# Decoder layer with differential attention, state-space branch and routed experts

A Trainium2 kernel in raw Bass, and a series of changes to it. Each change is traced through the code, then its result is given.

The kernel runs one decoder layer in three consecutive blocks, each giving SP, PE, ScalarE, VectorE and Pool a program of its own. The first block loops over `HEADS` steps of projections, differential attention and a chunked state-space branch. The second block projects both branches back, merges them through sigmoid gates over `KT` passes, normalises, routes tokens and scatters their row indices and weights into slots. The third block runs one body per expert and per overflow block: Pool gathers 96 rows, PE, VectorE and ScalarE compute a clamped SwiGLU, and Pool scatters the weighted rows into `out` with an add. Order comes from semaphores: `Signal.at` turns a step and a count into a threshold, and `Chain.link` waits on an engine's own previous instruction.

## The inputs

The reference program's inputs, by name, type and shape:

~~~text
x: float32 [1, 512, 1024]
g_mix: float32 [1, 1024]
w_in: float32 [1, 1024, 11296]
q_norm_g: float32 [1, 64]
k_norm_g: float32 [1, 64]
lambda_q1: float32 [1, 64]
lambda_k1: float32 [1, 64]
lambda_q2: float32 [1, 64]
lambda_k2: float32 [1, 64]
attn_sub_g: float32 [1, 128]
rel_bias: float32 [32, 8]
w_attn_o: float32 [1, 1024, 1024]
conv_w: float32 [1, 4, 4096]
conv_b: float32 [1, 4096]
dt_bias: float32 [1, 32]
a_log: float32 [1, 32]
d_skip: float32 [1, 32]
ssm_norm_g: float32 [1, 2048]
w_ssm_o: float32 [1, 2048, 1024]
w_out: float32 [1, 1024, 1024]
g_ffn: float32 [1, 1024]
w_router: float32 [1, 1024, 32]
b_router: float32 [1, 32]
w1: float32 [1, 32, 1024, 2048]
b1: float32 [1, 32, 2048]
w2: float32 [1, 32, 1024, 1024]
b2: float32 [1, 32, 1024]
~~~

## The kernel

This version passes the check below. Parts that the changes do not touch are left out, as marked.

~~~python
import math
from contextlib import ExitStack
import numpy as np
import concourse.bass as bass
from concourse import mybir
F32 = mybir.dt.float32
I32 = mybir.dt.int32
U32 = mybir.dt.uint32
ALU = mybir.AluOpType
ACT = mybir.ActivationFunctionType
AX = mybir.AxisListType.X
P = 128
D = 1024
T = 512
KT = D // P
NT = T // P
HEADS = 8
HD = 64
HPG = 4
SSM_H = 32
GW = 256
VZ = P + GW
CHT = 8
NPAR = 22
E = 32
TOPK = 4
CAP = 96
MAXQ = (T - 1) // CAP
NOV = (T * TOPK) // CAP
NB = E + NOV + 1
ROWS = T + CAP
RMS_EPS = 1e-6
SSM_EPS = 1e-5
LAMBDA_INIT = 0.8 - 0.6 * math.exp(0.0)
SWIGLU_LIMIT = 7.0
SWIGLU_ALPHA = 1.702
NEG = -1e30
GL = 384
SMALL = {}
# ... lines 40 to 44 left out
N_SMALL = _o
CONST = {}
_o = 0
for _n, _w in (("ident", P), ("tri", P), ("after", P), ("ones", P), ("block", P),
               ("iota_e", E), ("iota_b", NOV + 1)):
    CONST[_n] = (_o, _w)
    _o += _w
N_CONST = _o
class Signal:
    def __init__(self, sem, per_step=1, unit=1):
        self.sem, self.per_step, self.unit = sem, per_step, unit
    def at(self, step, k):
        return step * (self.per_step * self.unit) + k * self.unit
class Chain:
    def __init__(self, sem, per_step=0):
        self.sem, self.per_step, self.base, self.n = sem, per_step, 0, 0
        self.eng = self.step = None
    def start(self, eng, step=None):
        self.eng, self.step, self.n = eng, step, 0
    def link(self, ins):
        self.n += 1
        ins.then_inc(self.sem, 1)
        at = self.base + self.n
        self.eng.wait_ge(self.sem, at if self.step is None else self.step * self.per_step + at)
    def end(self, steps=1):
        if self.step is not None:
            assert self.n == self.per_step, ("links per step", self.n, self.per_step)
        self.base += self.n * steps
        self.n = 0
class Arena:
    def __init__(self, tensor, size):
        self.t, self.size, self.at = tensor, size, 0
    def reset(self, at=0):
        self.at = at
    def take(self, *shape):
        n = int(np.prod(shape))
        assert self.at + n <= self.size, ("arena", self.at + n, self.size)
        v = self.t[:, self.at:self.at + n]
        self.at += n
        if len(shape) == 2:
            v = v.rearrange("p (a b) -> p a b", a=shape[0])
        elif len(shape) == 3:
            v = v.rearrange("p (a b c) -> p a b c", a=shape[0], b=shape[1])
        return v
def apart(eng, sem):
    eng.wait_ge(sem, 80)
def bcast_inner(ap, n):
    return ap.unsqueeze(2).to_broadcast([ap.shape[0], ap.shape[1], n])
def bcast_mid(ap, n):
    return ap.unsqueeze(1).to_broadcast([ap.shape[0], n, ap.shape[1]])
DVE_LINKS, ACT_LINKS, MOE_LINKS = 40, 21, 17
def decoder_layer(nc, x, small, consts, onehot_rows, gffn, rel_bias, par, w_mix, w_vz, w_dt, w_o, w_out, w_rt, w1, w2, b12,
                  tok_ids, pads, out):
    with ExitStack() as ctx:
        def sb(name, shape, dt=F32):
            return ctx.enter_context(nc.sbuf_tensor(name, shape, dt))
        def sem(name):
            return ctx.enter_context(nc.semaphore(name))
        def sig(name, per_step=1, unit=1):
            return Signal(sem(name), per_step, unit)
        h2_rows = nc.dram_tensor("h2_rows", (ROWS, D), F32, kind="Internal").ap()
        dist_rows = nc.dram_tensor("dist_rows", (HEADS, GL), F32, kind="Internal").ap()
        bias_rows = nc.dram_tensor("bias_rows", (HEADS, P, 2 * P), F32, kind="Internal").ap()
        slot_rows = nc.dram_tensor("slot_rows", (CAP * NB, 2), I32, kind="Internal").ap()
        bank = [ctx.enter_context(nc.psum_tensor(f"bank{b}", [P, 512], F32)) for b in range(8)]
# ... lines 110 to 116 left out
        def sm(name):
            o, w = SMALL[name]
            return smalls[:, o:o + w]
        def cn(name, a=0, n=None):
            o, w = CONST[name]
            return cst[:, o + a:o + (w if n is None else a + n)]
# ... lines 123 to 142 left out
        L = aux_mem.take(2, T)
# ... lines 144 to 239 left out
        mi = sb("mi", [P, NT, 8], U32)
        desti = sb("desti", [P, NT * TOPK], I32)
        pay = sb("pay", [P, NT * TOPK, 2], I32)
        slots = sb("slots", [CAP, NB, 2], I32)
        ovexp_i = sb("ovexp_i", [P, NOV + 2], I32)
        ex = Arena(keep, 8192)
        xg, xT, actT = ex.take(D), ex.take(KT, CAP), ex.take(KT, CAP)
        g_buf, u_buf, s_buf = ex.take(2, CAP), ex.take(2, CAP), ex.take(2, CAP)
        yT, y_rows, b12_sb, b_cur = ex.take(KT, CAP), ex.take(D), ex.take(E * 24), ex.take(24)
        spare = sb("spare", [CAP, 3])
        spare_used = [sig("spare_used0"), sig("spare_used1")]
        g_idx, s_idx = sb("g_idx", [CAP, 1], I32), sb("s_idx", [CAP, 1], I32)
        w_cur = sb("w_cur", [CAP, 1])
        b12_in, spare_ready = sem("b12_in"), sem("spare_ready")
        x_rows = x.rearrange("a s d -> (a s) d")
        with nc.Block() as block:
            MIX_ORDER = (1, 2, 3, 4, 5, 6, 11, 12)
            @block.sync
            def _(sp):
                sp.dma_start(cst[:], consts).then_inc(consts_in, 16)
                sp.dma_start(smalls[:], small).then_inc(consts_in, 16)
                xin = wm_sb.rearrange("p a b c -> p (a b c)")
                for t in range(NT):
                    sp.dma_start(xin[:, t * D:(t + 1) * D], x_rows[t * P:(t + 1) * P, :]).then_inc(x_in[t], 16)
                sp.dma_start(dT.rearrange("p a b -> p (a b)")[:, 0:KT * SSM_H], w_dt).then_inc(wdt_in, 16)
                sp.dma_start(par_sb[:], par).then_inc(consts_in, 16)
                sp.dma_start(conv.rearrange("p a b -> p (a b)")[0:32, 0:HEADS], rel_bias).then_inc(consts_in, 16)
                sp.dma_start(conv[0:32, 2, 0:GL], onehot_rows).then_inc(consts_in, 16)
                sp.dma_start(wvz_sb.rearrange("p a b -> p (a b)"), w_vz[0]).then_inc(wvz_in.sem, 16)
                sp.wait_ge(dist_read, 1)
                sp.dma_start(dist_rows, conv[0:HEADS, 1, 0:GL]).then_inc(dist_out, 16)
                sp.wait_ge(dist_out, 16)
                sp.dma_start(bias_rows, toeplitz(dist_rows)).then_inc(dist_out, 16)
                sp.wait_ge(dist_out, 32)
                sp.wait_ge(hT_banks, 2 * NT)
                for n in range(CHT):
                    sp.dma_start(wm_sb[:, n].rearrange("p a b -> p (a b)"), w_mix[0, :, n]).then_inc(
                        w_in_sig[n].sem, 16)
                sp.dma_start(biasT[:], bias_rows[0]).then_inc(bias_in.sem, 16)
                with sp.Fori(0, HEADS - 1) as i:
                    for n in range(6):
                        sp.wait_ge(proj_done.sem, proj_done.at(i, MIX_ORDER[n]))
                        sp.dma_start(wm_sb[:, n].rearrange("p a b -> p (a b)"),
                                     w_mix[bass.ds(i + 1, 1), :, n].rearrange("a p n -> (a p) n")).then_inc(
                            w_in_sig[n].sem, 16)
                    sp.wait_ge(proj_done.sem, proj_done.at(i, 10))
                    sp.dma_start(wvz_sb.rearrange("p a b -> p (a b)"),
                                 w_vz[bass.ds(i + 1, 1)].rearrange("a p n -> (a p) n")).then_inc(wvz_in.sem, 16)
                    sp.wait_ge(logits_ready.sem, logits_ready.at(i, 4))
                    sp.dma_start(biasT[:], bias_rows[bass.ds(i + 1, 1)].rearrange("a p n -> (a p) n")).then_inc(bias_in.sem, 16)
                    for n in (6, 7):
                        sp.wait_ge(proj_done.sem, proj_done.at(i, MIX_ORDER[n]))
                        sp.dma_start(wm_sb[:, n].rearrange("p a b -> p (a b)"),
                                     w_mix[bass.ds(i + 1, 1), :, n].rearrange("a p n -> (a p) n")).then_inc(
                            w_in_sig[n].sem, 16)
                sp.wait_ge(m0_read.sem, m0_read.at(HEADS, 0))
                sp.wait_ge(m1_read.sem, m1_read.at(HEADS, 0))
                for n in range(3):
                    sp.dma_start(wo_sb[:, n].rearrange("p a b -> p (a b)"), w_o[0, :, n]).then_inc(wo_in[n].sem, 16)
                sp.dma_start(wout_sb.rearrange("p k n -> p (k n)"), w_out).then_inc(wout_in, 16)
                sp.dma_start(gffn_sb, gffn).then_inc(gffn_in, 16)
                sp.dma_start(wrt_sb.rearrange("p a b -> p (a b)"), w_rt).then_inc(wrt_in, 16)
                for t in range(2):
                    sp.dma_start(xr_sb[:, t], x_rows[t * P:(t + 1) * P, :]).then_inc(xr_in[t], 16)
                sp.dma_start(slot_rows.rearrange("(s b) c -> s (b c)", s=CAP), pads).then_inc(pads_out, 16)
                sp.dma_start(pay[:].rearrange("p a b -> p (a b)"), tok_ids).then_inc(wrt_in, 16)
                for j in range(6):
                    sp.dma_start(w1_sb[:, j], w1[0, j]).then_inc(w1_in[j].sem, 16)
            @block.gpsimd
            def _(pool):
                pool.wait_ge(decays_ready, 3)
                with pool.Fori(0, HEADS) as i:
                    h4 = i * HPG
                    def heads(table, u):
                        return table[:, u, bass.ds(h4, HPG)]
                    def make_am(u):
                        pool.wait_ge(seg_ready.sem, seg_ready.at(i, u))
                        pool.tensor_tensor(am, bcast_mid(tri, HPG), bcast_inner(heads(a_all, u), P),
                                           ALU.mult).then_inc(am_ready.sem, 1)
                    def make_xs(u):
                        pool.wait_ge(m0_read.sem, m0_read.at(i, u + 1))
                        pool.wait_ge(m1_ready.sem, m1_ready.at(i, min(2 * u, 6)))
                        pool.wait_ge(ydiag_ready.sem, ydiag_ready.at(i, u))
                        pool.wait_ge(y_read.sem, y_read.at(i, u))
                        xv = xb[:, u, 0:GW].rearrange("p (h c) -> p h c", h=HPG)
                        for dst, src in ((xdt, heads(dtv, u)), (xw, heads(wend, u))):
                            pool.tensor_tensor(dst.rearrange("p (h c) -> p h c", h=HPG), xv,
                                               bcast_inner(src, HD), ALU.mult)
                        dsk = SMALL["d_skip"][0]
                        pool.tensor_tensor(xd.rearrange("p (h c) -> p h c", h=HPG), xv,
                                           bcast_inner(smalls[:, bass.ds(h4 + dsk, HPG)], HD),
                                           ALU.mult).then_inc(xs_ready.sem, 1)
                    for u in range(NT):
                        make_am(u)
                        make_xs(u)
            @block.scalar
            def _(act):
                ch = act_step
                ch.start(act)
                act.preload_act_table_set("natural_log_exp_and_others")
                xin = wm_sb.rearrange("p a b c -> p (a b c)")
                act.wait_ge(consts_in, 80)
                act.wait_ge(lam_ready, 1)
                for t in range(NT):
                    xt = xin[:, t * D:(t + 1) * D]
                    act.wait_ge(x_in[t], 16)
                    ch.link(act.activation(sqx, xt, ACT.Square, accum_out=st[:, t:t + 1]))
                    ch.link(act.activation(st[:, t:t + 1], st[:, t:t + 1], ACT.Ln, bias=eps[:, 0:1], scale=1.0 / D))
                    ch.link(act.activation(st[:, t:t + 1], st[:, t:t + 1], ACT.Exp, scale=-0.5))
                    act.activation(xt, xt, ACT.Copy, scale=st[:, t:t + 1]).then_inc(h_ready, 1)
                act.wait_ge(lam_ready, 2)
                ch.link(act.activation(lam_t[:, HD:HD + 2], lam_t[:, HD:HD + 2], ACT.Exp))
# ... lines 352 to 358 left out
                act.activation(wend[:], cum[:, 1], ACT.Exp)
                act.activation(eaend[:], cum[:, 2], ACT.Exp).then_inc(decays_ready, 1)
                ch.end()
                ch = act_loop
                with act.Fori(0, HEADS) as i:
                    ch.start(act, i)
                    def tap(n):
                        act.wait_ge(proj_done.sem, proj_done.at(i, n + 1))
                        act.wait_ge(m0_ready.sem, m0_ready.at(i, 0))
                        apart(act, consts_in)
                        p0 = i * NPAR
                        act.activation(conv[:, n], proj_b[n % 2][:], ACT.Identity,
                                       scale=par_sb[:, bass.ds(p0 + (4 * n + 3), 1)],
                                       bias=par_sb[:, bass.ds(p0 + (16 + n), 1)]).then_inc(taps_ready.sem, 1)
                    def silu(n):
                        act.wait_ge(conv_ready.sem, conv_ready.at(i, n + 1))
                        act.activation(conv[:, n], conv[:, n], ACT.Silu).then_inc(silu_ready.sem, 1)
                    def squares(n):
                        act.wait_ge(proj_done.sem, proj_done.at(i, 5 + n))
                        act.wait_ge(scores_ready.sem, scores_ready.at(i, 0))
                        act.wait_ge(m1_read.sem, m1_read.at(i, 0))
                        ch.link(act.activation(qk[:, n], proj_b[n][:], ACT.Copy))
                        act.activation(sq[:, n], proj_b[n][:], ACT.Square).then_inc(proj_read.sem, 1)
                    def root(n):
                        act.wait_ge(sums_ready.sem, sums_ready.at(i, n + 1))
                        ch.link(act.activation(sq[:, n], s_b[n][:], ACT.Ln, bias=eps[:, 0:1], scale=1.0 / HD))
                        act.activation(sq[:, n], sq[:, n], ACT.Exp, scale=-0.5).then_inc(root_ready.sem, 1)
                    def take_vz(t):
                        act.wait_ge(proj_done.sem, proj_done.at(i, 7 + t))
                        if t:
                            act.wait_ge(z_ready.sem, z_ready.at(i, t))
                        else:
                            act.wait_ge(m1_ready.sem, m1_ready.at(i, 0))
                            act.wait_ge(y_ready.sem, y_ready.at(i, 0))
                        ch.link(act.activation(vz[:, t], proj_b[t % 2][:, 0:VZ], ACT.Copy))
                        act.activation(ez, proj_b[t % 2][:, P:VZ], ACT.Exp, scale=-1.0).then_inc(proj_read.sem, 1)
# ... lines 395 to 398 left out
                    def make_decay(u):
                        act.wait_ge(seg_ready.sem, seg_ready.at(i, u + 1))
                        act.wait_ge(mix_ready.sem, mix_ready.at(i, u))
                        act.activation(decay.rearrange("p a b -> p (a b)"), seg_b[:], ACT.Exp).then_inc(
                            decay_ready.sem, 1)
                    def softmax_exp(u):
                        n = (u + 1) * P
                        act.wait_ge(max_ready.sem, max_ready.at(i, u + 1))
                        for m in range(2):
                            ins = act.activation(L[:, m, 0:n], L[:, m, 0:n], ACT.Exp, bias=st[:, 8 + m:9 + m],
                                                 accum_out=st[:, 10 + m:11 + m])
                        ins.then_inc(exp_ready.sem, 1)
                    def take_diff(u, k):
                        act.wait_ge(m0_ready.sem, m0_ready.at(i, k))
                        act.wait_ge(m1_ready.sem, m1_ready.at(i, 0))
                        src = m0_b[:, 0:(u + 1) * P].rearrange("p (a b) -> p a b", a=u + 1)
                        act.activation(dT[:, 0:u + 1, u * P:(u + 1) * P], src, ACT.Copy).then_inc(m0_read.sem, 1)
                    def norm_y(u, k):
                        act.wait_ge(y_ready.sem, y_ready.at(i, u + 1))
                        act.wait_ge(m0_ready.sem, m0_ready.at(i, k))
                        ch.link(act.activation(yn[:], ybuf, ACT.Square, accum_out=st[:, 16:17]))
                        ch.link(act.activation(st[:, 16:17], st[:, 16:17], ACT.Ln, bias=eps[:, 1:2], scale=1.0 / GW))
                        ch.link(act.activation(st[:, 16:17], st[:, 16:17], ACT.Exp, scale=-0.5))
                        act.activation(yn[:], ybuf, ACT.Copy, scale=st[:, 16:17]).then_inc(yn_ready.sem, 1)
                    def take_y(u, k):
                        act.wait_ge(m0_ready.sem, m0_ready.at(i, k))
                        apart(act, consts_in)
                        for j in range(2):
                            dst = ssmT[:, bass.ds(i * 2 + j, 1), u * P:(u + 1) * P].rearrange("p a b -> p (a b)")
                            ins = act.activation(dst, m0_b[:, j * P:(j + 1) * P], ACT.Copy,
                                                 scale=par_sb[:, bass.ds(i * NPAR + (20 + j), 1)])
                        ins.then_inc(m0_read.sem, 1)
                    def take_gate(n):
                        act.wait_ge(proj_done.sem, proj_done.at(i, 11 + n))
                        apart(act, consts_in)
                        dst = gateT[:, n, bass.ds(i, 1), :].rearrange("p a b -> p (a b)")
                        act.activation(dst, proj_b[n][:], ACT.Copy).then_inc(proj_read.sem, 1)
                    tap(0)
                    tap(1)
                    silu(0)
                    tap(2)
                    silu(1)
                    tap(3)
                    silu(2)
# ... lines 443 to 473 left out
                    norm_y(3, 11)
                    act.wait_ge(m1_ready.sem, m1_ready.at(i, 8))
                    act.activation(sq[:, 0], m1_b[:], ACT.Square).then_inc(osq_ready.sem, 1)
                    take_gate(1)
                    act.wait_ge(osum_ready.sem, osum_ready.at(i, 1))
                    ch.link(act.activation(sq[:, 1], s_b[0][:], ACT.Ln, bias=eps[:, 0:1], scale=1.0 / P))
                    act.activation(sq[:, 1], sq[:, 1], ACT.Exp, scale=-0.5).then_inc(oroot_ready.sem, 1)
                    take_y(3, 12)
                ch.end(HEADS)
                act.wait_ge(proj_read.sem, proj_read.at(HEADS, 0))
                with act.Fori(0, KT) as i:
                    act.activation(gateT[:, 0, bass.ds(i, 1), :].rearrange("p a b -> p (a b)"),
                                   gateT[:, 0, bass.ds(i, 1), :].rearrange("p a b -> p (a b)"), ACT.Sigmoid)
                    act.activation(gateT[:, 1, bass.ds(i, 1), :].rearrange("p a b -> p (a b)"),
                                   gateT[:, 1, bass.ds(i, 1), :].rearrange("p a b -> p (a b)"),
                                   ACT.Sigmoid).then_inc(sigm_ready, 1)
            @block.vector
            def _(dve):
                ch = dve_step
                ch.start(dve)
                dve.memset(eps[:, 0:1], RMS_EPS)
                ch.link(dve.memset(eps[:, 1:2], SSM_EPS))
                dve.wait_ge(consts_in, 80)
                ch.link(dve.tensor_scalar(sm("qg"), sm("qg"), HD ** -0.5, None, ALU.mult))
                dve.tensor_scalar(sm("subg"), sm("subg"), 1.0 - LAMBDA_INIT, None, ALU.mult).then_inc(lam_ready, 1)
                ch.link(dve.tensor_tensor_reduce(lam_t[:, 0:HD], sm("lq1"), sm("lk1"), 1.0, 0.0, ALU.mult, ALU.add,
                                                 lam_t[:, HD:HD + 1]))
                dve.tensor_tensor_reduce(lam_t[:, 0:HD], sm("lq2"), sm("lk2"), 1.0, 0.0, ALU.mult, ALU.add,
# ... lines 502 to 529 left out
                with dve.Fori(0, HEADS) as i:
# ... lines 531 to 639 left out
                    make_diff(3, 8)
                    make_y(3)
                    dve.wait_ge(oroot_ready.sem, oroot_ready.at(i, 1))
                    dve.scalar_tensor_tensor(out=attnT[:, bass.ds(i, 1), :].rearrange("p a b -> p (a b)"),
                                             in0=m1_b[:], scalar=sm("subg"), in1=sq[:, 1], op0=ALU.mult,
                                             op1=ALU.mult).then_inc(m1_read.sem, 1)
                ch.end(HEADS)
            @block.tensor
            def _(pe):
                pe.wait_ge(consts_in, 80)
                rb = conv.rearrange("p a b -> p (a b)")[0:32, 0:HEADS]
                pe.matmul(s_b[0][0:HEADS, 0:GL], rb, conv[0:32, 2, 0:GL], start=True, stop=True)
                pe.matmul(s_b[1][:, 0:HEADS], conv[0:32, 2, 0:1].to_broadcast([32, P]), rb,
                          start=True, stop=True).then_inc(dist_ready, 1)
                xin = wm_sb.rearrange("p a b c -> p (a b c)")
                for b in range(2 * NT):
                    t, half = b // 2, b % 2
                    pe.wait_ge(h_ready, t + 1)
                    if b >= 2:
# ... lines 659 to 812 left out
        with nc.Block() as block:
            out_rows = out
            @block.sync
            def _(sp):
                with sp.Fori(0, KT - 1) as i:
                    sp.wait_ge(attn_out_ready.sem, attn_out_ready.at(i, 1))
                    for n in range(3):
                        if n == 1:
                            sp.wait_ge(ssm_out_ready.sem, ssm_out_ready.at(i, 1))
                        sp.dma_start(wo_sb[:, n].rearrange("p a b -> p (a b)"),
                                     w_o[bass.ds(i + 1, 1), :, n].rearrange("a p n -> (a p) n")).then_inc(
                            wo_in[n].sem, 16)
                sp.wait_ge(zero_ready, 1)
                sp.dma_start(h2_rows[T:ROWS, :], zero_rows(zeros)).then_inc(pads_out, 16)
                sp.dma_start(out_rows[T:ROWS, :], zero_rows(zeros)).then_inc(pads_out, 16)
                sp.wait_ge(pads_out, 48)
                for t in range(NT):
                    rows = slice(t * P, (t + 1) * P)
                    sp.wait_ge(x1_ready, 2 * (t + 1))
                    if t < 2:
                        sp.dma_start(xr_sb[:, t], x_rows[(t + 2) * P:(t + 3) * P, :]).then_inc(
                            xr_in[t + 2], 16)
                    sp.dma_start(out_rows[rows, :], x1_buf[:, t % 2]).then_inc(x1_out, 16)
                    sp.wait_ge(h2_ready, t + 1)
                    sp.dma_start(h2_rows[rows, :], h2_buf[:, t % 2]).then_inc(h2_out, 16)
                    sp.wait_ge(x1_out, 16 * (t + 1))
                    sp.wait_ge(h2_out, 16 * (t + 1))
                sp.wait_ge(res_ready, 2 * NT)
                for k in range(8):
                    sp.dma_start(w2_sb[:, k], w2[0, k]).then_inc(w2_in[k].sem, 16)
                sp.wait_ge(logit_ready, NT)
                for j in (6, 7):
                    sp.dma_start(w1_sb[:, j], w1[0, j]).then_inc(w1_in[j].sem, 16)
                sp.dma_start(b12_sb, b12).then_inc(b12_in, 16)
                sp.wait_ge(slots_out, 16 * NT * TOPK)
                sp.dma_start(slots[:].rearrange("s b c -> s (b c)"),
                             slot_rows.rearrange("(s b) c -> s (b c)", s=CAP)).then_inc(slots_in, 16)
# ... lines 850 to 905 left out
            def _(act):
                ch = act_step
                ch.start(act)
                act.preload_act_table_set("natural_log_exp_and_others")
                for t in range(NT):
                    act.wait_ge(x1_ready, 2 * (t + 1))
                    if t >= 2:
                        act.wait_ge(h2_out, 16 * (t - 1))
                        act.wait_ge(h2T_ready, 2 * (t - 1))
                    else:
                        act.wait_ge(merged_ready.sem, merged_ready.at(KT, 0))
                    h2 = h2_buf[:, t % 2]
                    ch.link(act.activation(h2, x1_buf[:, t % 2], ACT.Square, accum_out=st[:, 20:21]))
                    ch.link(act.activation(st[:, 20:21], st[:, 20:21], ACT.Ln, bias=eps[:, 0:1], scale=1.0 / D))
                    ch.link(act.activation(st[:, 20:21], st[:, 20:21], ACT.Exp, scale=-0.5))
                    act.activation(h2, x1_buf[:, t % 2], ACT.Copy, scale=st[:, 20:21]).then_inc(x1n_ready, 1)
                    for half in range(2):
                        act.wait_ge(h2T_ready, 2 * t + half + 1)
                        if t:
                            act.wait_ge(logit_ready, t)
                        act.activation(h2T[:, 4 * half:4 * half + 4],
                                       bank[4 + half][:].rearrange("p (a b) -> p a b", a=4),
                                       ACT.Copy).then_inc(h2T_read, 1)
                act.wait_ge(rt_exp, 1)
                act.activation(wgt, wgt, ACT.Exp).then_inc(rt_exp, 1)
                ch.end()
            @block.vector
            def _(dve):
                with dve.Fori(0, KT) as i:
                    g0 = gateT[:, 0, bass.ds(i, 1), :].rearrange("p a b -> p (a b)")
                    g1 = gateT[:, 1, bass.ds(i, 1), :].rearrange("p a b -> p (a b)")
                    dve.wait_ge(attn_out_ready.sem, attn_out_ready.at(i, 1))
                    dve.wait_ge(merged_ready.sem, merged_ready.at(i, 0))
                    dve.tensor_tensor(L[:, 0], bank[0][:], g0, ALU.mult).then_inc(attn_out_read.sem, 1)
                    dve.wait_ge(ssm_out_ready.sem, ssm_out_ready.at(i, 1))
                    dve.tensor_tensor(L[:, 1], bank[1][:], g1, ALU.mult).then_inc(ssm_out_read.sem, 1)
                    dve.wait_ge(attn_out_read.sem, attn_out_read.at(i, 1))
                    dve.wait_ge(ssm_out_read.sem, ssm_out_read.at(i, 1))
                    dve.tensor_tensor(g0, L[:, 0], L[:, 1], ALU.add).then_inc(merged_ready.sem, 1)
                dve.memset(zeros, 0.0).then_inc(zero_ready, 1)
                ch = dve_step
                ch.start(dve)
# ... lines 948 to 1027 left out
            def _(pool):
                pool.wait_ge(dest_ready, 1)
                pool.wait_ge(pads_out, 48)
                for n in range(NT * TOPK):
                    pool.indirect_dma_start(slot_rows, bass.IndirectOffsetOnAxis(ap=desti[:, n:n + 1], axis=0),
                                            pay[:, n, :], None).then_inc(slots_out, 16)
                pool.wait_ge(slots_out, 16 * NT * TOPK)
        with nc.Block() as block:
            def blocks(eng, body):
                many = eng.value_load(ovexp_i[0:1, NOV + 1:NOV + 2], min_val=0, max_val=NOV)
                with eng.Fori(0, E) as b:
                    body(b, b)
                with eng.Fori(0, NOV) as o:
                    with eng.If(o < many):
                        body(o + E, o)
            @block.sync
            def _(sp):
                sp.wait_ge(dest_ready, 2)
                many = sp.value_load(ovexp_i[0:1, NOV + 1:NOV + 2], min_val=0, max_val=NOV)
                def load(b, e):
                    for j in range(8):
                        sp.wait_ge(gu_ready.sem, gu_ready.at(b, j + 1))
                        sp.dma_start(w1_sb[:, j], w1[bass.ds(e, 1), j].rearrange("a p n -> (a p) n")).then_inc(
                            w1_in[j].sem, 16)
                    for k in range(8):
                        sp.wait_ge(w2_used.sem, w2_used.at(b, k + 1))
                        sp.dma_start(w2_sb[:, k], w2[bass.ds(e, 1), k].rearrange("a p n -> (a p) n")).then_inc(
                            w2_in[k].sem, 16)
                with sp.Fori(0, E - 1) as b:
                    load(b, b + 1)
                with sp.Fori(0, NOV) as o:
                    with sp.If(o < many):
                        load(o + (E - 1), sp.value_load(ovexp_i[0:1, bass.ds(o, 1)], min_val=0, max_val=E - 1))
            @block.tensor
            def _(pe):
                def turn_x(b):
                    pe.wait_ge(gather_in.sem, gather_in.at(b, 1))
                    pe.wait_ge(xt_read.sem, xt_read.at(b, 0))
                    for half in range(2):
                        for k in range(4):
                            c = (4 * half + k) * P
                            ins = pe.transpose(bank[4 + half][:, k * CAP:(k + 1) * CAP], xg[0:CAP, c:c + P],
                                               ident[0:CAP, 0:CAP])
                        ins.then_inc(xt_ready.sem, 1)
                def body(b, _):
                    pe.wait_ge(xt_read.sem, xt_read.at(b, 2))
                    for j in range(8):
                        pe.wait_ge(w1_in[j].sem, w1_in[j].at(b, 1))
                        pe.wait_ge(gu_read.sem, gu_read.at(b, max(j - 1, 0)))
                        w = w1_sb[:, j].rearrange("p (g k n) -> p g k n", g=2, k=KT)
                        for g in range(2):
                            for k in range(KT):
                                ins = pe.matmul(bank[j % 2][:, g * CAP:(g + 1) * CAP], w[:, g, k], xT[:, k],
                                                start=(k == 0), stop=(k == KT - 1))
                        ins.then_inc(gu_ready.sem, 1)
                    pe.wait_ge(yT_ready.sem, yT_ready.at(b, 0))
                    for k in range(8):
                        pe.wait_ge(w2_in[k].sem, w2_in[k].at(b, 1))
                        pe.wait_ge(act_ready.sem, act_ready.at(b, k + 1))
                        for d in range(KT):
                            ins = pe.matmul(bank[2 + d // 4][:, (d % 4) * CAP:(d % 4 + 1) * CAP],
                                            w2_sb[:, k, d * P:(d + 1) * P], actT[:, k],
                                            start=(k == 0 and d % 4 == 0), stop=(k == 7), skip_group_check=True)
                        ins.then_inc(w2_used.sem, 1)
                    turn_x(b + 1)
                    pe.wait_ge(yrow_ready.sem, yrow_ready.at(b, 0))
                    for half in range(2):
                        pe.wait_ge(yT_ready.sem, yT_ready.at(b, half + 1))
                        for k in range(4):
                            ins = pe.transpose(bank[6 + half][0:CAP, k * P:(k + 1) * P], yT[:, 4 * half + k], ident)
                        ins.then_inc(yt_ready.sem, 1)
                pe.wait_ge(dest_ready, 2)
                turn_x(0)
                blocks(pe, body)
            @block.scalar
            def _(act):
                def take_x(b):
                    for half in range(2):
                        act.wait_ge(xt_ready.sem, xt_ready.at(b, half + 1))
                        act.activation(xT[:, 4 * half:4 * half + 4],
                                       bank[4 + half][:, 0:4 * CAP].rearrange("p (a b) -> p a b", a=4),
                                       ACT.Copy).then_inc(xt_read.sem, 1)
                def body(b, _):
                    for j in range(8):
                        act.wait_ge(gate_ready.sem, gate_ready.at(b, j + 1))
                        act.wait_ge(act_ready.sem, act_ready.at(b, max(j - 1, 0)))
                        act.activation(s_buf[:, j % 2], g_buf[:, j % 2], ACT.Sigmoid,
                                       scale=SWIGLU_ALPHA).then_inc(swish_ready.sem, 1)
                    take_x(b + 1)
                    act.wait_ge(scatter_done.sem, scatter_done.at(b, 0))
                    act.wait_ge(idx_ready.sem, idx_ready.at(b, 2))
                    for half in range(2):
                        act.wait_ge(yt_ready.sem, yt_ready.at(b, half + 1))
                        act.activation(y_rows[0:CAP, half * 512:(half + 1) * 512], bank[6 + half][0:CAP, :], ACT.Copy,
                                       scale=w_cur[:, 0:1]).then_inc(yrow_ready.sem, 1)
                act.wait_ge(dest_ready, 2)
                act.wait_ge(slots_in, 16)
                take_x(0)
                blocks(act, body)
            @block.vector
            def _(dve):
                ch = dve_moe
                def block_body(b, e):
                    ch.start(dve, b)
                    dve.wait_ge(yT_ready.sem, yT_ready.at(b, 0))
                    ch.link(dve.tensor_copy(b_cur, b12_sb[:, bass.ds(e * 24, 24)]))
                    def clamp(j):
                        dve.wait_ge(act_ready.sem, act_ready.at(b, max(j - 1, 0)))
                        dve.wait_ge(gu_ready.sem, gu_ready.at(b, j + 1))
                        dve.tensor_scalar(g_buf[:, j % 2], bank[j % 2][:, 0:CAP], b_cur[:, j:j + 1], SWIGLU_LIMIT,
                                          ALU.add, ALU.min).then_inc(gate_ready.sem, 1)
                        dve.tensor_scalar(u_buf[:, j % 2], bank[j % 2][:, CAP:2 * CAP], b_cur[:, 8 + j:9 + j],
                                          SWIGLU_LIMIT, ALU.add, ALU.min).then_inc(gu_read.sem, 1)
                        dve.wait_ge(gu_read.sem, gu_read.at(b, j + 1))
                        ch.link(dve.tensor_scalar(u_buf[:, j % 2], u_buf[:, j % 2], -SWIGLU_LIMIT, 1.0, ALU.max,
                                                  ALU.add))
                    def swiglu(j):
                        dve.wait_ge(swish_ready.sem, swish_ready.at(b, j + 1))
                        ch.link(dve.tensor_tensor(g_buf[:, j % 2], g_buf[:, j % 2], s_buf[:, j % 2], ALU.mult))
                        dve.tensor_tensor(actT[:, j], g_buf[:, j % 2], u_buf[:, j % 2], ALU.mult).then_inc(
                            act_ready.sem, 1)
                    clamp(0)
                    for j in range(1, 8):
                        clamp(j)
                        swiglu(j - 1)
                    swiglu(7)
                    dve.wait_ge(w2_used.sem, w2_used.at(b, 8))
                    dve.wait_ge(yt_ready.sem, yt_ready.at(b, 0))
                    for half in range(2):
                        dve.tensor_tensor(yT[:, 4 * half:4 * half + 4],
                                          bank[2 + half][:, 0:4 * CAP].rearrange("p (a b) -> p a b", a=4),
                                          bcast_inner(b_cur[:, 16 + 4 * half:20 + 4 * half], CAP),
                                          ALU.add).then_inc(yT_ready.sem, 1)
                    assert ch.n == ch.per_step, ("links per block", ch.n)
                def body(b, o):
                    if o is b:
                        block_body(b, b)
                    else:
                        block_body(b, dve.value_load(ovexp_i[0:1, bass.ds(o, 1)], min_val=0, max_val=E - 1))
                dve.wait_ge(dest_ready, 2)
                dve.wait_ge(b12_in, 16)
                blocks(dve, body)
            @block.gpsimd
            def _(pool):
                def carry_waits(n, b):
                    pool.wait_ge(spare_used[n].sem, spare_used[n].at(b, 0))
                    pool.tensor_tensor(spare[:, n:n + 1], spare[:, 2:3], spare[:, 2:3], ALU.add).then_inc(
                        spare_used[n].sem, 1)
                def gather(b):
                    pool.tensor_copy(g_idx[:], slots[:, bass.ds(b, 1), 0:1].rearrange("s a c -> s (a c)")).then_inc(
                        idx_ready.sem, 1)
                    pool.wait_ge(idx_ready.sem, idx_ready.at(b, 1))
                    carry_waits(0, b)
                    pool.indirect_dma_start(xg[0:CAP, :], None, h2_rows,
                                            bass.IndirectOffsetOnAxis(ap=g_idx[:, 0:1], axis=0)).then_inc(
                        gather_in.sem, 16)
                def body(b, _):
                    pool.wait_ge(yrow_ready.sem, yrow_ready.at(b, 0))
                    pool.tensor_copy(w_cur[:], slots[:].bitcast(F32)[:, bass.ds(b, 1), 1:2].rearrange("s a c -> s (a c)"))
                    pool.tensor_copy(s_idx[:], slots[:, bass.ds(b, 1), 0:1].rearrange("s a c -> s (a c)")).then_inc(
                        idx_ready.sem, 1)
                    pool.wait_ge(xt_ready.sem, xt_ready.at(b, 2))
                    gather(b + 1)
                    pool.wait_ge(yrow_ready.sem, yrow_ready.at(b, 2))
                    carry_waits(1, b)
                    pool.indirect_dma_start(out, bass.IndirectOffsetOnAxis(ap=s_idx[:, 0:1], axis=0),
                                            y_rows[0:CAP, :], None, compute_op=ALU.add).then_inc(
                        scatter_done.sem, 16)
                    pool.wait_ge(scatter_done.sem, scatter_done.at(b, 1))
                pool.memset(spare[:], 0).then_inc(spare_ready, 1)
                pool.wait_ge(spare_ready, 1)
                pool.wait_ge(slots_in, 16)
                pool.wait_ge(dest_ready, 2)
                pool.wait_ge(h2_out, 16 * NT)
                pool.wait_ge(x1_out, 16 * NT)
                gather(0)
                blocks(pool, body)
def toeplitz(rows):
    return bass.AP(tensor=rows.tensor, offset=rows.offset + (P - 1), ap=[[GL, HEADS], [-1, P], [1, 2 * P]])
def zero_rows(zeros):
    return zeros[0:CAP].unsqueeze(1).to_broadcast([CAP, D // 32, 32])
def constants():
    c = np.zeros((P, N_CONST), np.float32)
    r = np.arange(P)
    def put(name, a):
        o, w = CONST[name]
        c[:a.shape[0], o:o + w] = a
# ... lines 1215 to 1225 left out
    put("iota_e", np.tile(np.arange(E), (P, 1)))
    put("iota_b", np.tile(np.arange(NOV + 1), (P, 1)))
# ... lines 1228 to 1232 left out
def lay_out(i):
    def rep(a):
        return np.broadcast_to(np.asarray(a).reshape(1, -1), (P, np.asarray(a).size))
    def cols(a):
        return np.asarray(a).reshape(-1, P).T
    parts = {"g_mix": cols(i["g_mix"]), "qg": np.tile(i["q_norm_g"][0], 2)[:, None],
             "kg": np.tile(i["k_norm_g"][0], 2)[:, None], "subg": i["attn_sub_g"][0][:, None],
# ... lines 1240 to 1272 left out
def kernel(**inputs):
# ... lines 1274 to 1277 left out
    for name, a in lay_out(inputs).items():
        a = np.ascontiguousarray(a)
        arrays[f"in_{name}"] = a
        args.append(nc.dram_tensor(f"in_{name}", a.shape, mybir.dt.from_np(a.dtype), kind="ExternalInput").ap())
    args.append(nc.dram_tensor("out_rows", (ROWS, D), F32, kind="ExternalOutput").ap())
# ... lines 1283 to 1286 left out
~~~

## The check

Each version is built for the chip and then run in the instruction-level simulator with its race detector on. The run must end, and the outputs must be finite and agree with the reference within bounds. A version can fail by a data race (a PSUM bank conflict among them), a semaphore race, a deadlock, NaN or inf, wrong values, a read of memory that it has not written, or a refusal by the build. The simulator fills memory that was never written with NaN and refuses most reads of bytes that still belong to an earlier tile.

## Change 1, to the kernel above

~~~diff
--- before.py
+++ after.py
@@ -1114,7 +1114,6 @@
                         act.activation(s_buf[:, j % 2], g_buf[:, j % 2], ACT.Sigmoid,
                                        scale=SWIGLU_ALPHA).then_inc(swish_ready.sem, 1)
                     take_x(b + 1)
-                    act.wait_ge(scatter_done.sem, scatter_done.at(b, 0))
                     act.wait_ge(idx_ready.sem, idx_ready.at(b, 2))
                     for half in range(2):
                         act.wait_ge(yt_ready.sem, yt_ready.at(b, half + 1))
~~~

The change deletes ScalarE's wait on `scatter_done` at the start of each block's evacuation of `bank[6 + half]` into `y_rows`, leaving the wait on `idx_ready` there. Two things are to be checked: whether `idx_ready.at(b, 2)` is reached only after the previous block's scatter has finished reading `y_rows`, and whether `yrow_ready.at(b, 2)` still holds each scatter back until both halves are written.

`idx_ready` gains one count in `gather(0)` and two in each Pool `body`: the `s_idx` copy, then the `g_idx` copy of `gather(b + 1)`. When Pool enters block b the count is 2b + 1, so `idx_ready.at(b, 2)`, 2b + 2, needs block b's own `s_idx` copy. Pool issues that copy only after the previous body's last line, `pool.wait_ge(scatter_done.sem, scatter_done.at(b, 1))`, has seen 16 counts for every scatter issued. The Trainium skill's page "DMA: Bandwidth & Descriptors" states that the full 16 means all data has landed. The scatter of block b - 1 is therefore done with `y_rows` before ScalarE writes it. Block 0 has no earlier scatter.

Each of the two activations into `y_rows` increments `yrow_ready` once, so `yrow_ready.at(b, 2)` is 2b + 2. ScalarE cannot add block b + 1's counts early, because its next write waits for `idx_ready` at 2b + 4, which lies behind this scatter. Pool thus scatters after both halves of block b, and `y_rows` stays unchanged until the scatter ends.

Verdict: it passes the check.

Result: the version passed the check.

## Change 2, to the kernel above

~~~diff
--- before.py
+++ after.py
@@ -246,11 +246,8 @@
         xg, xT, actT = ex.take(D), ex.take(KT, CAP), ex.take(KT, CAP)
         g_buf, u_buf, s_buf = ex.take(2, CAP), ex.take(2, CAP), ex.take(2, CAP)
         yT, y_rows, b12_sb, b_cur = ex.take(KT, CAP), ex.take(D), ex.take(E * 24), ex.take(24)
-        spare = sb("spare", [CAP, 3])
-        spare_used = [sig("spare_used0"), sig("spare_used1")]
         g_idx, s_idx = sb("g_idx", [CAP, 1], I32), sb("s_idx", [CAP, 1], I32)
-        w_cur = sb("w_cur", [CAP, 1])
-        b12_in, spare_ready = sem("b12_in"), sem("spare_ready")
+        b12_in = sem("b12_in")
         x_rows = x.rearrange("a s d -> (a s) d")
         with nc.Block() as block:
             MIX_ORDER = (1, 2, 3, 4, 5, 6, 11, 12)
@@ -1115,11 +1112,12 @@
                                        scale=SWIGLU_ALPHA).then_inc(swish_ready.sem, 1)
                     take_x(b + 1)
                     act.wait_ge(scatter_done.sem, scatter_done.at(b, 0))
-                    act.wait_ge(idx_ready.sem, idx_ready.at(b, 2))
+                    w = slots[:].rearrange("s b c -> s (b c)").bitcast(F32)[:, bass.ds(b * 2 + 1, 1)]
                     for half in range(2):
                         act.wait_ge(yt_ready.sem, yt_ready.at(b, half + 1))
+                        apart(act, consts_in)
                         act.activation(y_rows[0:CAP, half * 512:(half + 1) * 512], bank[6 + half][0:CAP, :], ACT.Copy,
-                                       scale=w_cur[:, 0:1]).then_inc(yrow_ready.sem, 1)
+                                       scale=w).then_inc(yrow_ready.sem, 1)
                 act.wait_ge(dest_ready, 2)
                 act.wait_ge(slots_in, 16)
                 take_x(0)
@@ -1169,33 +1167,25 @@
                 blocks(dve, body)
             @block.gpsimd
             def _(pool):
-                def carry_waits(n, b):
-                    pool.wait_ge(spare_used[n].sem, spare_used[n].at(b, 0))
-                    pool.tensor_tensor(spare[:, n:n + 1], spare[:, 2:3], spare[:, 2:3], ALU.add).then_inc(
-                        spare_used[n].sem, 1)
                 def gather(b):
                     pool.tensor_copy(g_idx[:], slots[:, bass.ds(b, 1), 0:1].rearrange("s a c -> s (a c)")).then_inc(
                         idx_ready.sem, 1)
                     pool.wait_ge(idx_ready.sem, idx_ready.at(b, 1))
-                    carry_waits(0, b)
+                    apart(pool, consts_in)
                     pool.indirect_dma_start(xg[0:CAP, :], None, h2_rows,
                                             bass.IndirectOffsetOnAxis(ap=g_idx[:, 0:1], axis=0)).then_inc(
                         gather_in.sem, 16)
                 def body(b, _):
-                    pool.wait_ge(yrow_ready.sem, yrow_ready.at(b, 0))
-                    pool.tensor_copy(w_cur[:], slots[:].bitcast(F32)[:, bass.ds(b, 1), 1:2].rearrange("s a c -> s (a c)"))
                     pool.tensor_copy(s_idx[:], slots[:, bass.ds(b, 1), 0:1].rearrange("s a c -> s (a c)")).then_inc(
                         idx_ready.sem, 1)
                     pool.wait_ge(xt_ready.sem, xt_ready.at(b, 2))
                     gather(b + 1)
                     pool.wait_ge(yrow_ready.sem, yrow_ready.at(b, 2))
-                    carry_waits(1, b)
+                    apart(pool, consts_in)
                     pool.indirect_dma_start(out, bass.IndirectOffsetOnAxis(ap=s_idx[:, 0:1], axis=0),
                                             y_rows[0:CAP, :], None, compute_op=ALU.add).then_inc(
                         scatter_done.sem, 16)
                     pool.wait_ge(scatter_done.sem, scatter_done.at(b, 1))
-                pool.memset(spare[:], 0).then_inc(spare_ready, 1)
-                pool.wait_ge(spare_ready, 1)
                 pool.wait_ge(slots_in, 16)
                 pool.wait_ge(dest_ready, 2)
                 pool.wait_ge(h2_out, 16 * NT)
~~~

The change removes `w_cur`, `spare` and `carry_waits`, puts `apart` before both indirect DMAs, and has ScalarE read its scale from `slots` at a register offset after `apart`. Two things are to be checked: whether the indirect DMAs and the scaled activation build and keep their ordering with `apart` before them, and whether `s_idx` is rewritten only after the previous scatter has finished with it.

`apart` is `eng.wait_ge(sem, 80)`, a constant threshold that SP's five `consts_in` loads of 16 reach. `take_gate` already places it between a wait that depends on `i` and an activation at a register offset, and the second block issues indirect DMAs right behind the constant `pool.wait_ge(pads_out, 48)`. The new sequences use those forms. The data waits remain: `idx_ready.at(b, 1)`, 2b + 1, includes block b's `g_idx` copy; `yrow_ready.at(b, 2)`, 2b + 2, includes both halves of `y_rows`. ScalarE's scale comes from `slots`, loaded before `slots_in` reaches 16 and only read in the block loop. `scatter_done.at(b, 0)`, 16b, still precedes ScalarE's writes to `y_rows`.

`s_idx` is read by the scatter, and each `body` ends with `pool.wait_ge(scatter_done.sem, scatter_done.at(b, 1))`. Pool reaches the next `s_idx` copy only after that, when the earlier scatter has landed. The deleted wait on `yrow_ready.at(b, 0)`, which stood before the copy into `w_cur`, asked for 2b, a count that Pool has already waited for before the previous block's scatter, and `w_cur` is gone. `idx_ready` still gains two counts per block, so its thresholds fit.

Verdict: it passes the check.

Result: the version passed the check.

## Change 3, to the kernel above

~~~diff
--- before.py
+++ after.py
@@ -1115,11 +1115,12 @@
                                        scale=SWIGLU_ALPHA).then_inc(swish_ready.sem, 1)
                     take_x(b + 1)
                     act.wait_ge(scatter_done.sem, scatter_done.at(b, 0))
-                    act.wait_ge(idx_ready.sem, idx_ready.at(b, 2))
+                    w = slots[:].rearrange("s b c -> s (b c)").bitcast(F32)[:, bass.ds(b * 2 + 1, 1)]
                     for half in range(2):
                         act.wait_ge(yt_ready.sem, yt_ready.at(b, half + 1))
+                        apart(act, consts_in)
                         act.activation(y_rows[0:CAP, half * 512:(half + 1) * 512], bank[6 + half][0:CAP, :], ACT.Copy,
-                                       scale=w_cur[:, 0:1]).then_inc(yrow_ready.sem, 1)
+                                       scale=w).then_inc(yrow_ready.sem, 1)
                 act.wait_ge(dest_ready, 2)
                 act.wait_ge(slots_in, 16)
                 take_x(0)
~~~

The change has ScalarE take its scale from `slots` at a register offset, replaces its `idx_ready` wait with `apart` calls, and leaves Pool's copy into `w_cur` in place. Two things are to be checked: whether the column `b * 2 + 1` of `slots` holds block b's weights once `slots_in` is reached, and whether `scatter_done.at(b, 0)` protects `y_rows` without the `idx_ready` wait.

`slots` is `[CAP, NB, 2]` in int32, with NB = 32 + 21 + 1 = 54. Flattened over `(b c)`, column 2b + 1 is entry b, component 1, the same element that Pool's `slots[:].bitcast(F32)[:, bass.ds(b, 1), 1:2]` copies into `w_cur`. The last block is b = 52, so the highest column is 105 of 108. SP fills all of `slots` with one DMA that adds 16 to `slots_in`, issued after `slots_out` reaches 16 × 16 = 256. ScalarE waits for `slots_in` at 16 before `take_x(0)`, and the block loop only reads `slots`. Every weight is in place without `w_cur`.

`scatter_done.at(b, 0)` is 16b. Pool waits out each scatter with `scatter_done.at(b, 1)` before entering the next body, so scatters never share the count, and 16b means that scatters 0 to b - 1 have finished reading `y_rows`. ScalarE writes `y_rows` after that wait. The `idx_ready` wait guarded ScalarE's read of `w_cur`, which no longer happens. `apart` asks for 80 counts, and the five constant loads supply 5 × 16.

Verdict: it passes the check.

Result: the version passed the check.

## Change 4, to the kernel above

~~~diff
--- before.py
+++ after.py
@@ -1177,7 +1177,7 @@
                     pool.tensor_copy(g_idx[:], slots[:, bass.ds(b, 1), 0:1].rearrange("s a c -> s (a c)")).then_inc(
                         idx_ready.sem, 1)
                     pool.wait_ge(idx_ready.sem, idx_ready.at(b, 1))
-                    carry_waits(0, b)
+                    apart(pool, consts_in)
                     pool.indirect_dma_start(xg[0:CAP, :], None, h2_rows,
                                             bass.IndirectOffsetOnAxis(ap=g_idx[:, 0:1], axis=0)).then_inc(
                         gather_in.sem, 16)
@@ -1189,7 +1189,7 @@
                     pool.wait_ge(xt_ready.sem, xt_ready.at(b, 2))
                     gather(b + 1)
                     pool.wait_ge(yrow_ready.sem, yrow_ready.at(b, 2))
-                    carry_waits(1, b)
+                    apart(pool, consts_in)
                     pool.indirect_dma_start(out, bass.IndirectOffsetOnAxis(ap=s_idx[:, 0:1], axis=0),
                                             y_rows[0:CAP, :], None, compute_op=ALU.add).then_inc(
                         scatter_done.sem, 16)
~~~

The change replaces both `carry_waits` calls on Pool, before the gather and before the scatter, with `apart(pool, consts_in)`. Two things are to be checked: whether each indirect DMA builds with `apart` and the earlier wait in front of it, and whether `idx_ready.at(b, 1)` and `yrow_ready.at(b, 2)` still order `g_idx` and `y_rows` ahead of the DMAs that read them.

`carry_waits` waited on `spare_used[n]`, added a column of `spare` to itself and incremented that semaphore again; the gather and the scatter read none of this. In its place stands a wait for `consts_in` at 80, a constant that SP's five loads of 16 reach. The second block's Pool program already issues `indirect_dma_start` right behind the constant `pool.wait_ge(pads_out, 48)`, and `take_gate` already has a wait on `i` followed by `apart`, so both forms exist in code that builds.

`idx_ready` stands at 2b before block b's `g_idx` copy, and `idx_ready.at(b, 1)` is 2b + 1, so Pool issues the gather after that copy has completed. `g_idx` is rewritten for b + 1 only after `xt_ready.at(b, 2)`, which PE's transposes raise after `gather_in.at(b, 1)`; the earlier gather has landed by then. For the scatter, `yrow_ready.at(b, 2)` is 2b + 2, one count per activation into `y_rows`, so both halves are written. The closing `scatter_done` wait keeps `s_idx` and `y_rows` unchanged until the scatter ends.

Verdict: it passes the check.

Result: the version passed the check.

## Change 5, to the kernel above

~~~diff
--- before.py
+++ after.py
@@ -1194,8 +1194,6 @@
                                             y_rows[0:CAP, :], None, compute_op=ALU.add).then_inc(
                         scatter_done.sem, 16)
                     pool.wait_ge(scatter_done.sem, scatter_done.at(b, 1))
-                pool.memset(spare[:], 0).then_inc(spare_ready, 1)
-                pool.wait_ge(spare_ready, 1)
                 pool.wait_ge(slots_in, 16)
                 pool.wait_ge(dest_ready, 2)
                 pool.wait_ge(h2_out, 16 * NT)
~~~

The change deletes Pool's memset of `spare` and the wait on `spare_ready` that followed it. Two things are to be checked: whether `spare[:, 2:3]` has been written before `carry_waits` reads it as both inputs of its add, and whether Pool's remaining waits on `slots_in`, `dest_ready`, `h2_out` and `x1_out` cover everything that the first `gather(0)` uses.

`spare` is declared as `sb("spare", [CAP, 3])`, and the deleted `pool.memset(spare[:], 0)` wrote all three columns. `carry_waits(n, b)` is called with n = 0 and n = 1, so its add writes `spare[:, 0:1]` or `spare[:, 1:2]`; both of its inputs are `spare[:, 2:3]`. With the memset gone column 2 is written by neither call.

Pool's remaining waits cover the gather's data. `slots_in` at 16 means that `slots` is loaded, `h2_out` at 16 × 4 = 64 means that the four row tiles of `h2_rows` are stored, and `x1_out` at 64 says the same for `out`. None of them concerns `spare`.

`gather(0)` copies `g_idx`, passes `idx_ready.at(0, 1)` with one count, and enters `carry_waits(0, 0)`. There `spare_used[0].at(0, 0)` is 0, so the add starts at once and reads 96 partitions of column 2 that were never written. The simulator refuses that read. On a chip the sums would stay in columns 0 and 1, which neither indirect DMA uses, so only the simulator's rule is broken.

Verdict: it reads memory that it has not written, or goes out of bounds.

Result: the version read memory that it had not written, or went out of bounds.

~~~text
RuntimeError: Attempt to read data for sbuf tensor spare (id: 28) accessed memory that's uninitialized
~~~

## Change 6, to the kernel above

~~~diff
--- before.py
+++ after.py
@@ -1115,7 +1115,7 @@
                                        scale=SWIGLU_ALPHA).then_inc(swish_ready.sem, 1)
                     take_x(b + 1)
                     act.wait_ge(scatter_done.sem, scatter_done.at(b, 0))
-                    act.wait_ge(idx_ready.sem, idx_ready.at(b, 2))
+                    w = slots[:].rearrange("s b c -> s (b c)").bitcast(F32)[:, bass.ds(b * 2 + 1, 1)]
                     for half in range(2):
                         act.wait_ge(yt_ready.sem, yt_ready.at(b, half + 1))
                         act.activation(y_rows[0:CAP, half * 512:(half + 1) * 512], bank[6 + half][0:CAP, :], ACT.Copy,
~~~

The change replaces ScalarE's wait on `idx_ready` with a definition of `w`, a view of `slots`, while the activation into `y_rows` keeps `scale=w_cur[:, 0:1]`. Two things are to be checked: whether defining the view `w` with a register offset and no use leaves the build unaffected, and whether Pool's write of `w_cur` for block b is ordered before ScalarE's read.

`w` appears only on the line that defines it; the activation still prints `scale=w_cur[:, 0:1]`. A view is an address description that no instruction takes here, and its highest column, 2 × 52 + 1 = 105, lies inside the 108 of `slots`. The build receives the same activation.

Pool's `body` writes `w_cur`, then copies `s_idx` with a count on `idx_ready`, then calls `gather(b + 1)`, which waits for `idx_ready` at 2b + 3 before its DMA. That count needs the `s_idx` copy to be complete, and the Trainium skill's page "GPSIMD Engine Reference" says that each core starts an instruction after finishing its share of the one before, so `w_cur` is written too. The DMA raises `gather_in` to 16(b + 2). PE's `turn_x(b + 1)` waits for exactly that and stands before the `yT` transposes that raise `yt_ready`. ScalarE reads `w_cur` after `yt_ready.at(b, half + 1)`, hence after block b's write.

Pool's next write waits for `yrow_ready` at 2(b + 1), after both reads, and `scatter_done.at(b, 0)` still guards `y_rows`.

Verdict: it passes the check.

Result: the version passed the check.

## Change 7, to the kernel above

~~~diff
--- before.py
+++ after.py
@@ -1182,8 +1182,6 @@
                                             bass.IndirectOffsetOnAxis(ap=g_idx[:, 0:1], axis=0)).then_inc(
                         gather_in.sem, 16)
                 def body(b, _):
-                    pool.wait_ge(yrow_ready.sem, yrow_ready.at(b, 0))
-                    pool.tensor_copy(w_cur[:], slots[:].bitcast(F32)[:, bass.ds(b, 1), 1:2].rearrange("s a c -> s (a c)"))
                     pool.tensor_copy(s_idx[:], slots[:, bass.ds(b, 1), 0:1].rearrange("s a c -> s (a c)")).then_inc(
                         idx_ready.sem, 1)
                     pool.wait_ge(xt_ready.sem, xt_ready.at(b, 2))
~~~

The change deletes, from Pool's `body`, the wait on `yrow_ready.at(b, 0)` and the copy of block b's weights from `slots` into `w_cur`. Two things are to be checked: whether Pool rewrites `s_idx` only after the previous block's scatter has finished with it, and whether `w_cur` holds block b's weights when ScalarE reads it as the scale for `y_rows`.

Each `body` on Pool ends with `pool.wait_ge(scatter_done.sem, scatter_done.at(b, 1))`, which asks for 16 counts per scatter issued. The next body's `s_idx` copy stands behind it, so `s_idx` is rewritten after the previous scatter has landed, with or without the `yrow_ready` wait. The copy still adds its count to `idx_ready`, so that semaphore keeps its two counts per block. This place holds.

`w_cur` is declared as `sb("w_cur", [CAP, 1])`, and the deleted `pool.tensor_copy(w_cur[:], ...)` is what filled it with column 1 of `slots`. ScalarE keeps `scale=w_cur[:, 0:1]`. In block 0 it passes `scatter_done.at(0, 0)`, which is 0, then `idx_ready.at(0, 2)`, which is 2: `gather(0)` supplies one count and the `s_idx` copy the other. That second count used to follow the weights' copy and now follows nothing that writes `w_cur`.

After `yt_ready.at(0, 1)` the first activation into `y_rows` reads 96 partitions of a scale that was never written. The simulator refuses the read; on a chip the expert rows would be multiplied by leftover bytes and added into `out`.

Verdict: it reads memory that it has not written, or goes out of bounds.

Result: the version read memory that it had not written, or went out of bounds.

~~~text
RuntimeError: Attempt to read data for sbuf tensor w_cur (id: 31) accessed memory that's uninitialized
~~~
